# A change to a kernel

A Trainium2 kernel in Tile. Each change is traced through the code before it is run; then its result is given, and at the end why.

## The inputs

From the reference program:

~~~python
D_MODEL = 1024
BATCH = 1
SEQ = 512
DEPTH = 2
N_A = DEPTH // 2
N_B = DEPTH - N_A
Q_BLOCK = 128
RMS_EPS = 1e-6
FOX_HEADS = 16
FOX_HEAD_DIM = D_MODEL // FOX_HEADS
FOX_WIDTH = FOX_HEADS * FOX_HEAD_DIM
MLA_HEADS = 16
MLA_NOPE = 64
MLA_ROPE = 32
MLA_V = 64
KV_RANK = 4 * MLA_V
Q_RANK = 12 * MLA_V
ROPE_THETA = 10000.0
D_FF = ((8 * D_MODEL // 3 + 255) // 256) * 256
kernel_name = "yoco_fox_mla_hybrid"
_drawn_inputs = setup_inputs
def setup_inputs(seed: int = 0) -> dict:
    key = jax.random.key(seed)
    ks = jax.random.split(key, 24)
    def nrm(k, shape, fan_in):
        return jax.random.normal(k, shape, jnp.float32) * (fan_in ** -0.5)
    def gain(k, shape):
        return 1.0 + 0.02 * jax.random.normal(k, shape, jnp.float32)
    x = jax.random.normal(ks[0], (BATCH, SEQ, D_MODEL), jnp.float32)
    positions = jnp.broadcast_to(jnp.arange(SEQ, dtype=jnp.int32), (BATCH, SEQ))
    return {
        "x": x,
        "positions": positions,
        "attn_norm": gain(ks[1], (DEPTH, D_MODEL)),
        "ffn_norm": gain(ks[2], (DEPTH, D_MODEL)),
        "w_gate": nrm(ks[3], (DEPTH, D_MODEL, D_FF), D_MODEL),
        "w_up": nrm(ks[4], (DEPTH, D_MODEL, D_FF), D_MODEL),
        "w_down": nrm(ks[5], (DEPTH, D_FF, D_MODEL), D_FF),
        "fox_w_in": nrm(ks[6], (N_A, D_MODEL, 3 * FOX_WIDTH + FOX_HEADS), D_MODEL),
        "fox_b_f": 3.0 + 0.5 * jax.random.normal(ks[7], (N_A, FOX_HEADS), jnp.float32),
        "fox_w_o": nrm(ks[8], (N_A, FOX_WIDTH, D_MODEL), FOX_WIDTH),
        "kv_norm": gain(ks[9], (D_MODEL,)),
        "w_kv_a": nrm(ks[10], (D_MODEL, KV_RANK + MLA_ROPE), D_MODEL),
        "ckv_norm": gain(ks[11], (KV_RANK,)),
        "w_uk": nrm(ks[12], (KV_RANK, MLA_HEADS, MLA_NOPE), KV_RANK),
        "w_uv": nrm(ks[13], (KV_RANK, MLA_HEADS, MLA_V), KV_RANK),
        "mla_w_dq": nrm(ks[14], (N_B, D_MODEL, Q_RANK), D_MODEL),
        "cq_norm": gain(ks[15], (N_B, Q_RANK)),
        "mla_w_uq": nrm(ks[16], (N_B, Q_RANK, MLA_HEADS * (MLA_NOPE + MLA_ROPE)), Q_RANK),
        "mla_w_o": nrm(ks[17], (N_B, MLA_HEADS * MLA_V, D_MODEL), MLA_HEADS * MLA_V),
        "final_norm": gain(ks[18], (D_MODEL,)),
    }
def setup_inputs(seed=0):
    import zlib
    import numpy as np
    out = dict(_drawn_inputs(seed))
    spreads = {}
    factors = {'attn_norm': 4.637,
     'ffn_norm': 2.735,
     'kv_norm': 8.0,
     'ckv_norm': 8.0,
     'cq_norm': 8.0,
     'final_norm': 2.908}
    for name, (base, spread) in spreads.items():
        noise = np.random.default_rng([zlib.crc32(name.encode()), seed]).standard_normal(out[name].shape)
        drawn = base * np.exp(spread * noise) if base else spread * noise
        out[name] = __import__('jax').numpy.asarray(drawn.astype(out[name].dtype))
    for name, factor in factors.items():
        out[name] = (out[name] * factor).astype(out[name].dtype)
    return out
~~~

## The kernel

This version passes the check below. Parts that the changes do not touch are left out, as marked.

~~~python
import math
from contextlib import ExitStack
import concourse.bass as bass
import concourse.tile as tile
from concourse import mybir
from concourse.masks import make_identity
from concourse._compat import with_exitstack
F32 = mybir.dt.float32
F32R = mybir.dt.float32r
BF16 = mybir.dt.bfloat16
I32 = mybir.dt.int32
AF = mybir.ActivationFunctionType
ALU = mybir.AluOpType
AX = mybir.AxisListType
P = 128
S = 512
NB = S // P
D = 1024
KT = D // P
FF = 2816
FT = FF // P
H = 16
NPAIR = H // 2
HD = 64
FOXW = H * HD
NOPE = 64
ROPE = 32
QW = NOPE + ROPE
KVR = 256
QR = 768
QT = QR // P
EPS = 1e-6
BIG = 1e30
CH = 1152
RND = 1.5 * 2.0 ** 23
TWO_PI = 2.0 * math.pi
def _two_pi_parts():
    import numpy as np
    parts, rest = [], TWO_PI
    for _ in range(3):
        m, e = math.frexp(rest)
        p = math.floor(math.ldexp(m, 12)) * math.ldexp(1.0, e - 12)
        parts.append(float(np.float32(p)))
        rest -= p
    parts.append(float(np.float32(rest)))
    return parts
# ... lines 47 to 54 left out
):
    nc = tc.nc
    PE, ACT, DVE, POOL, SP = nc.tensor, nc.scalar, nc.vector, nc.gpsimd, nc.sync
    const = ctx.enter_context(tc.tile_pool(name="const", bufs=1))
    wp = ctx.enter_context(tc.tile_pool(name="wp", bufs=3))
    big = ctx.enter_context(tc.tile_pool(name="big", bufs=2))
    tmp = ctx.enter_context(tc.tile_pool(name="tmp", bufs=4))
    small = ctx.enter_context(tc.tile_pool(name="small", bufs=8))
    PS = bass.MemoryType.PSUM
    ps_mm = ctx.enter_context(tc.tile_pool(name="ps_mm", bufs=2, space=PS))
    ps_s = ctx.enter_context(tc.tile_pool(name="ps_s", bufs=3, space=PS))
    ps_t = ctx.enter_context(tc.tile_pool(name="ps_t", bufs=2, space=PS))
    ps_o = ctx.enter_context(tc.tile_pool(name="ps_o", bufs=1, space=PS))
    def bank(pool, name):
        return pool.tile([P, 512], F32, name=name, tag="bank")
    dense_i = [0]
    def dense_bank():
        dense_i[0] += 1
        return bank(ps_mm if dense_i[0] % 5 < 2 else ps_s, "dn")
    def tmp_tile(name):
        return tmp.tile([P, 512], F32, name=name, tag="tmp")
    def kslice(w, c0, c1, k0=0, k1=None):
        v = w.rearrange("(k p) c -> p k c", p=P)
        return v[:, k0:(v.shape[1] if k1 is None else k1), c0:c1]
    def plain(n, shared=False):
        def f(stage, hi, lo):
            for a in range(0, n, 512):
                b = min(a + 512, n)
                ACT.copy(out=hi[:, a:b], in_=stage[:, a:b])
                (POOL if shared and a else DVE).tensor_tensor(
                    out=lo[:, a:b], in0=stage[:, a:b], in1=hi.bitcast(F32)[:, a:b], op=ALU.subtract)
        return f
    def gained(nk, nc_, gcol):
        def f(stage, hi, lo):
            for k in range(nk):
                sl = slice(k * nc_, (k + 1) * nc_)
                ACT.activation(out=hi[:, sl], in_=stage[:, sl], func=AF.Copy, scale=gcol(k))
                DVE.scalar_tensor_tensor(out=lo[:, sl], in0=stage[:, sl], scalar=gcol(k),
                                         in1=hi.bitcast(F32)[:, sl], op0=ALU.mult, op1=ALU.subtract)
        return f
    ACT_QUEUE = ("uk", "uq", "uv")
# ... lines 96 to 99 left out
    def spec(key, dmas, split):
        specs.append((key, dmas, split))
    def _dma(i):
        st = wp.tile([P, CH], F32, name="wstage", tag="ws", bufs=2)
# ... lines 104 to 114 left out
    def _split(i):
        hi = wp.tile([P, CH], F32R, name="whi", tag="wh")
        lo = wp.tile([P, CH], F32R, name="wlo", tag="wl")
        specs[i][2](stages.pop(i), hi, lo)
        splits[i] = (hi, lo)
    def advance(i):
        while ctr["dma"] < min(i + 3, len(specs)):
            while ctr["split"] < ctr["dma"] - 1:
                _split(ctr["split"])
                ctr["split"] += 1
            _dma(ctr["dma"])
            ctr["dma"] += 1
        while ctr["split"] < min(i + 2, len(specs)):
            _split(ctr["split"])
            ctr["split"] += 1
    def getw(key):
        i = ctr["get"]
        assert specs[i][0] == key, (specs[i][0], key)
        advance(i)
        ctr["get"] += 1
        return splits.pop(i)
    FOX_PAIRS = [6, 7, 0, 1, 2, 3, 4, 5]
    FOX_QUADS = [3, 0, 1, 2]
    def spec_cols(key, w, c0, n=P, nk=KT, gain=None, shared=False):
        spec(key, [(0, (nk, n), kslice(w, c0, c0 + n))],
             plain(nk * n, shared) if gain is None else gained(nk, n, gain))
    w_in = fox_w_in[0]
    def spec_fox_qk(pp):
        spec_cols(("q", pp), w_in, pp * P, shared=True)
        spec_cols(("k", pp), w_in, FOXW + pp * P, shared=True)
    def spec_fox_v(qd):
        n = 272 if qd == 3 else 256
        for hf in range(2):
            c0 = 2 * FOXW + qd * 256
            spec(("v", qd, hf), [(0, (4, n), kslice(w_in, c0, c0 + n, 4 * hf, 4 * hf + 4))],
                 plain(4 * n, qd != 3))
# ... lines 151 to 161 left out
    def spec_ffn_up(l):
        for m in range(FT):
            spec_cols(("g", l, m), w_gate[l], m * P)
            spec_cols(("u", l, m), w_up[l], m * P)
    DK = [(0, 8), (8, 15), (15, 22)]
    spec_ffn_up(0)
    for m in range(KT):
        for k0, k1 in DK:
            spec(("d", 0, m, k0), [(0, (k1 - k0, P), kslice(w_down[0], m * P, (m + 1) * P, k0, k1))],
                 plain((k1 - k0) * P))
    gain_t = const.tile([P, P], F32, name="gain_t")
    def gcol(base):
        return lambda k: gain_t[:, base + k:base + k + 1]
    G_ATTN, G_FFN, G_KV, G_CKV, G_CQ = 0, 16, 32, 40, 42
    for hf in range(2):
        spec(("kva", hf), [(0, (4, KVR + ROPE), kslice(w_kv_a, 0, KVR + ROPE, 4 * hf, 4 * hf + 4))],
             gained(4, KVR + ROPE, gcol(G_KV + 4 * hf)))
    for m in range(QT):
        spec_cols(("dq", m), mla_w_dq[0], m * P, gain=gcol(G_ATTN + 8))
    uk_f = w_uk.rearrange("r h d -> r (h d)")
    uv_f = w_uv.rearrange("r h d -> r (h d)")
    def spec_uk(pp):
        spec_cols(("uk", pp), uk_f, pp * P, nk=2)
    def spec_uv(qd):
        spec_cols(("uv", qd), uv_f, qd * 256, n=256, nk=2)
    def spec_uq(qd):
        for hf_ in range(2):
            spec(("uq", qd, hf_), [(0, (3, 4 * QW), kslice(mla_w_uq[0], qd * 4 * QW, (qd + 1) * 4 * QW,
                                                          3 * hf_, 3 * hf_ + 3))], plain(3 * 4 * QW))
    spec_uk(0)
    spec_uq(0)
    spec_uv(0)
    for i in range(NPAIR):
        qd = i // 2
        if i % 2 == 0:
            spec_uk(i + 1)
            if qd < 3:
                spec_uq(qd + 1)
        elif qd < 3:
            spec_uk(i + 1)
            spec_uv(qd + 1)
    for m in range(KT):
        spec_cols(("mwo", m), mla_w_o[0], m * P)
    spec_ffn_up(1)
    for hf in range(2):
        for k in range(0, FT, 2):
            spec(("d1", hf, k), [(0, (2, 512), kslice(w_down[1], hf * 512, hf * 512 + 512, k, k + 2))], plain(1024))
    ident = const.tile([P, P], F32, name="ident")
# ... lines 210 to 212 left out
    def load_gains(base, src):
        ACT.dma_start(out=grow[base:base + src.shape[0], 0:P], in_=src)
    warm = tmp.tile([P, S], BF16, name="warm", tag="tmp")
    DVE.memset(warm, 0.0)
    idle = small.tile([P, 1], F32, name="idle", tag="idle", bufs=1)
    POOL.memset(idle, 0.0)
    def preload(func, after):
        ACT.activation(out=idle, in_=after, func=func, scale=0.0)
    preload(AF.Exp, idle)
    def gain_columns(lo, hi):
        pg = bank(ps_o, "pg")
        if lo == G_ATTN:
            for _ in range(9):
                PE.matmul(pg, lhsT=warm[:, 0:P], rhs=warm, start=True, stop=True)
        PE.transpose(pg[:, 0:P], grow[:, 0:P], ident)
        DVE.tensor_copy(out=gain_t[:, lo:hi], in_=pg[:, lo:hi])
    SP.dma_start(out=grow[0:16, 0:P], in_=attn_norm.rearrange("l (k p) -> (l k) p", p=P))
    xtok = big.tile([P, NB, D], F32, name="xtok", tag="big")
# ... lines 231 to 239 left out
    mask = const.tile([P, S], F32, name="mask")
# ... lines 241 to 243 left out
    ones = const.tile([P, 1], F32, name="ones")
    POOL.memset(ones, 1.0)
    h_all = const.tile([P, KT, S], F32, name="h_all")
    hT = [h_all[:, k, :] for k in range(KT)]
    class Rms:
        def __init__(self, n, width, eps=EPS):
            self.n, self.width, self.eps, self.i = n, width, eps, 0
            self.acc = tmp_tile("acc")
        def add(self, src):
            if self.i == 0:
                ACT.activation(out=self.acc, in_=src, func=AF.Square)
            else:
                sq = tmp_tile("sq")
                ACT.activation(out=sq, in_=src, func=AF.Square)
                (DVE if self.i == self.n - 1 else POOL).tensor_tensor(out=self.acc, in0=self.acc, in1=sq, op=ALU.add)
            self.i += 1
        def finish(self):
            ss = bank(ps_o, "ss")
            for b in range(NB):
                PE.matmul(ss[:, b:b + 1], lhsT=self.acc[:, b * P:(b + 1) * P], rhs=ones,
                          start=(b == 0), stop=(b == NB - 1))
            return rsqrt_col(ss[:, 0:NB], self.width)
    def rsqrt_col(ssum, width):
        v = small.tile([P, NB], F32, name="ms", tag="ms", bufs=2)
        y = small.tile([P, NB], F32, name="inv_col", tag="icol", bufs=4)
        t = small.tile([P, NB], F32, name="nt", tag="nt", bufs=2)
        DVE.tensor_scalar(out=v, in0=ssum, scalar1=1.0 / width, scalar2=EPS, op0=ALU.mult, op1=ALU.add)
        DVE.tensor_scalar(out=y.bitcast(I32), in0=v.bitcast(I32), scalar1=-0.5, scalar2=float(0x5F3759DF),
                          op0=ALU.mult, op1=ALU.add)
        DVE.tensor_scalar(out=v, in0=v, scalar1=-0.5, scalar2=None, op0=ALU.mult)
        for _ in range(3):
# ... lines 275 to 278 left out
    def to_row(col, scale=1.0):
        yb = tmp_tile("yb").rearrange("p (b c) -> p b c", b=NB)
        DVE.tensor_copy(out=yb, in_=col.rearrange("p (b o) -> p b o", o=1).broadcast_to([P, NB, P]))
        pr = bank(ps_o, "pr")
        for b in range(NB):
            PE.transpose(pr[:, b * P:(b + 1) * P], yb[:, b, :], ident)
        row = const.tile([P, S], F32, name="inv_row", tag="inv_row", bufs=2)
        ACT.activation(out=row, in_=pr, func=AF.Copy, scale=scale)
        return row
    def mm3(o, wh, wl, xh, xl, start, stop):
        PE.matmul(o, lhsT=wh, rhs=xh, start=start, stop=False)
        PE.matmul(o, lhsT=wh, rhs=xl, start=False, stop=False)
        PE.matmul(o, lhsT=wl, rhs=xh, start=False, stop=stop)
    def kview(t, n=P):
        return t[:, :(t.shape[1] // n) * n].rearrange("p (k c) -> p k c", c=n)
    def dense(o, wt, xs, ks, first, last):
        wh, wl = kview(wt[0]), kview(wt[1])
        for i, k in enumerate(ks):
            mm3(o, wh[:, k, :], wl[:, k, :], xs[:, 0, k, :], xs[:, 1, k, :],
                first and i == 0, last and i == len(ks) - 1)
    def gained_split(dst, k, src, g):
        if g is None:
            ACT.copy(out=dst[:, 0, k, :], in_=src)
            DVE.tensor_tensor(out=dst[:, 1, k, :], in0=src, in1=dst.bitcast(F32)[:, 0, k, :], op=ALU.subtract)
        else:
            ACT.activation(out=dst[:, 0, k, :], in_=src, func=AF.Copy, scale=g)
            DVE.scalar_tensor_tensor(out=dst[:, 1, k, :], in0=src, scalar=g, in1=dst.bitcast(F32)[:, 0, k, :],
                                     op0=ALU.mult, op1=ALU.subtract)
    def new_xs(name):
        return big.tile([P, 2, KT, S], F32R, name=name, tag="big")
    PT_A = [(0, 0), (0, 1), (0, 2), (0, 3)]
    PT_B = [(1, 1), (1, 2), (1, 3)]
    PT_C = [(3, 3), (2, 2), (2, 3)]
    PV_BLK = [(0, 4, 0), (1, 8, 1), (2, 2, 2), (3, 0, 2)]
    POFF = [0, 128, 384, 768]
    T_FIRST = ((PT_A, 4), (PT_B, 8))
    T_LAST = ((PT_C, 1),)
    class Attn:
        def __init__(self, pool):
            self.pool = pool
            self.pt = [pool.tile([P, 11 * P], F32R, name=f"pt{i}") for i in range(2)]
            for t in self.pt:
                POOL.memset(t.bitcast(F32)[:, 0:P], 0.0)
        def scores(self, passes):
            sA, sB, sC = (bank(ps_s, "s") for _ in range(3))
            self.views = []
            for qb, (t, off, n) in enumerate(((sA, 0, 256), (sA, 256, 256), (sB, 0, 384), (sC, 0, 512))):
                for i, (a, b) in enumerate(passes):
                    PE.matmul(t[:, off:off + n], lhsT=a[:, qb * P:(qb + 1) * P], rhs=b[:, 0:n],
                              start=(i == 0), stop=(i == len(passes) - 1))
                self.views.append(t[:, off:off + (qb + 1) * P])
        def softmax(self):
            self.p = self.pool.tile([P, 10 * P], F32, name="p", tag="p", bufs=1)
            ssum = small.tile([P, NB], F32, name="ssum", tag="ssum", bufs=2)
            nm = small.tile([P, NB], F32, name="nm", tag="nm", bufs=2)
            rs = small.tile([P, NB], F32, name="rs", tag="rs", bufs=2)
# ... lines 335 to 349 left out
        def transposes(self, which):
            for blks, c0 in which:
                t = bank(ps_o if blks is PT_C else ps_t, "t")
                for i, (kb, qb) in enumerate(blks):
                    PE.transpose(t[:, i * P:(i + 1) * P],
                                 self.p[:, POFF[qb] + kb * P:POFF[qb] + (kb + 1) * P], ident)
                n = len(blks) * P
                sl = slice(c0 * P, c0 * P + n)
                ACT.copy(out=self.pt[0][:, sl], in_=t[:, :n])
                DVE.tensor_tensor(out=self.pt[1][:, sl], in0=t[:, :n], in1=self.pt[0].bitcast(F32)[:, sl],
                                  op=ALU.subtract)
        def values(self, v, oraw, hb):
            o = bank(ps_o, "o")
            mms = [(kb, blk, q0, part) for kb, blk, q0 in PV_BLK for part in range(2)]
            for i, (kb, blk, q0, part) in enumerate(mms):
                n = S - q0 * P
                PE.matmul(o[:, q0 * P:S], lhsT=v(kb), rhs=self.pt[part][:, blk * P:blk * P + n],
                          start=(i == 0), stop=(i == len(mms) - 1))
            ot = tmp_tile("ot")
            ACT.copy(out=ot[0:64], in_=o[64:128])
            DVE.tensor_tensor(out=oraw[hb * 64:hb * 64 + 64], in0=o[0:64], in1=ot[0:64], op=ALU.add)
    def distribute(fills, steps, at):
        share = sum(c for c, _ in steps) / len(at)
        done = 0.0
        for c, f in steps:
            fills.setdefault(at[min(int((done + 0.5 * c) / share), len(at) - 1)], []).append(f)
            done += c
    def attention(att, order, passes, v, oT, fills):
        n_heads = 2 * len(order)
        att.scores(passes(0))
        att.softmax()
        for f in fills.get(-1, []):
            f()
        for n in range(n_heads):
            p, hb = divmod(n, 2)
            more = n + 1 < n_heads
            if more:
                att.scores(passes(n + 1))
            att.transposes(T_FIRST)
            att.transposes(T_LAST)
            if more:
                att.softmax()
            for f in fills.get(n, []):
                f()
            if hb == 0:
                oraw = tmp_tile("oraw")
            att.values(v(n), oraw, hb)
            if hb == 1:
                pp = order[p]
                ACT.copy(out=oT[:, 0, pp, :], in_=oraw)
                (POOL if more else DVE).tensor_tensor(
                    out=oT[:, 1, pp, :], in0=oraw, in1=oT.bitcast(F32)[:, 0, pp, :], op=ALU.subtract)
        for f in fills.get(n_heads, []):
            f()
    def out_step(prefix, opened, oT, order, m, c0, c1):
        def go():
            if m not in opened:
                opened[m] = getw((prefix, m)), bank(ps_mm if m < 2 else ps_s, "wo"), 0
            w, o, done = opened[m]
            dense(o, w, oT, order[c0:c1], done == 0, False)
            opened[m] = w, o, c1
        return go
    def v_unit(key, src, nk, halves, V, new_v, col, extra=None):
        steps = []
        st = {}
        n = 272 if extra else 256
        def go(hf, ks, b):
            if "w" not in st or st["hf"] != hf:
                st["w"] = getw(key(hf))
                st["hf"] = hf
                if not V:
                    V.extend(new_v())
            if hf == 0 and extra:
                st[b] = (dense_bank(), 0)
            elif hf == 0:
                st[b] = (st[b - 1][0] if b % 2 else bank(ps_mm, "vv"), (b % 2) * 256)
            wh = st["w"][0][:, :len(ks) * n].rearrange("p (k c) -> p k c", c=n)
            wl = st["w"][1][:, :len(ks) * n].rearrange("p (k c) -> p k c", c=n)
            t, off = st[b]
            first = hf == 0 and off == 0
            last = hf == halves - 1 and (extra or off == 256)
            for i, k in enumerate(ks):
                xh = src[:, 0, k, b * P:(b + 1) * P]
                xl = src[:, 1, k, b * P:(b + 1) * P]
                f, l = i == 0, i == len(ks) - 1
                PE.matmul(t[:, off:off + n], lhsT=xh, rhs=wh[:, i, :], start=first and f, stop=False)
                PE.matmul(t[:, off:off + n], lhsT=xh, rhs=wl[:, i, :], start=False, stop=False)
                PE.matmul(t[:, off:off + n], lhsT=xl, rhs=wh[:, i, :], start=False, stop=bool(last and l))
            if hf == halves - 1 and (extra or off == 256):
                for bb in ([b] if extra else [b - 1, b]):
                    tt, oo = st[bb]
                    for pr in range(2):
                        pv = tt[:, oo + pr * P:oo + (pr + 1) * P].rearrange("p (h d) -> p h d", h=2)
                        if col is None:
                            ACT.copy(out=V[pr][:, bb, :, 0:64], in_=pv)
                            DVE.tensor_tensor(out=V[pr][:, bb, :, 64:128], in0=pv,
                                              in1=V[pr].bitcast(F32)[:, bb, :, 0:64], op=ALU.subtract)
                        else:
                            c = col[:, bb:bb + 1]
                            ACT.activation(out=V[pr][:, bb, :, 0:64], in_=pv, func=AF.Copy, scale=c)
                            DVE.scalar_tensor_tensor(out=V[pr][:, bb, :, 64:128], in0=pv, scalar=c,
                                                     in1=V[pr].bitcast(F32)[:, bb, :, 0:64],
                                                     op0=ALU.mult, op1=ALU.subtract)
                    if extra:
                        extra(bb, tt[:, 256:272])
        per = nk // halves
        for hf in range(halves):
            for b in range(NB):
                ks = list(range(hf * per, (hf + 1) * per))
                steps.append((per * 3 * 0.109, lambda hf=hf, ks=ks, b=b: go(hf, ks, b)))
        return steps
    xs = new_xs("xs_fox")
    ssx = small.tile([P, NB, 2], F32, name="ssx", tag="ssx", bufs=1)
    xps = [ps_t, ps_t, ps_s, ps_s, ps_s, ps_o, ps_mm, ps_t]
    xbanks = []
    def keep(k):
        if k in (1, 2, 3, 4):
            DVE.tensor_copy(out=hT[k], in_=xbanks[k])
        else:
            ACT.copy(out=hT[k], in_=xbanks[k])
    def square(b):
        for hf in range(2):
            v = xtok[:, b, hf * 512:(hf + 1) * 512]
            jk = tmp_tile("junk")
            if b < 1:
                POOL.tensor_tensor(out=jk, in0=v, in1=v, op=ALU.mult)
                DVE.tensor_reduce(out=ssx[:, b, hf:hf + 1], in_=jk, axis=AX.X, op=ALU.add)
            else:
                ACT.activation(out=jk, in_=v, func=AF.Square, accum_out=ssx[:, b, hf:hf + 1])
    ET = mybir.EngineType
    with tc.manual_schedule(engines={ET.Activation, ET.DVE}):
# ... lines 481 to 497 left out
        sx = small.tile([P, NB], F32, name="sx", tag="ssum", bufs=2)
        DVE.tensor_tensor(out=sx, in0=ssx[:, :, 0], in1=ssx[:, :, 1], op=ALU.add)
        icol = rsqrt_col(sx, D)
        irow = to_row(icol)
    with ExitStack() as fx:
        fpool = fx.enter_context(tc.tile_pool(name="fox", bufs=1))
        qk = [fpool.tile([P, 4, S], F32R, name=f"qk{i}") for i in range(3)]
# ... lines 505 to 509 left out
        load_gains(G_CKV, ckv_norm.rearrange("(k p) -> k p", p=P))
        load_gains(G_CQ, cq_norm[0].rearrange("(k p) -> k p", p=P))
        gain_columns(G_FFN, G_CQ + QT)
        irow8 = fpool.tile([P, S], F32, name="irow8")
        POOL.tensor_scalar(out=irow8, in0=irow, scalar1=-HD ** -0.5, scalar2=1.0, op0=ALU.mult, op1=ALU.mult)
        bfr = fpool.tile([P, H], F32, name="bfr")
        ACT.dma_start(out=bfr, in_=fox_b_f.broadcast_to([P, H]))
        fl = fpool.tile([P, NB, H], F32, name="fl")
        frows = fpool.tile([P, S], F32R, name="frows")
        att = Attn(fpool)
        def vtiles():
            return [fpool.tile([P, NB, 2, P], F32R, name="v", tag="v", bufs=4) for _ in range(2)]
        def decay_rows(dst, head):
            fr = frows.bitcast(F32)
            SP.dma_start(out=dst[66:68, 2, :], in_=fr[head:head + 33:32, :])
            SP.dma_start(out=dst[64:66, 3, :], in_=fr[64 + head:64 + head + 33:32, :])
        def qk_units(pp, seq):
            steps = []
            for w, key in enumerate(("q", "k")):
                st = {}
                for c in range(4):
                    def go(c=c, w=w, key=key, st=st):
                        if c == 0:
                            st["w"] = getw((key, pp))
                            st["o"] = bank(ps_mm, "qkp")
                        dense(st["o"], st["w"], xs, [2 * c, 2 * c + 1], c == 0, c == 3)
                        if c == 3:
                            f = tmp_tile("qf")
                            DVE.tensor_tensor(out=f, in0=st["o"], in1=irow8 if w == 0 else irow, op=ALU.mult)
                            hl = fpool.tile([P, 2, S], F32R, name="hl", tag="hl", bufs=2)
                            ACT.copy(out=hl[:, 0, :], in_=f)
                            DVE.tensor_tensor(out=hl[:, 1, :], in0=f, in1=hl.bitcast(F32)[:, 0, :], op=ALU.subtract)
                            hf = hl.bitcast(F32)
                            for hb in range(2):
                                head = 2 * pp + hb
                                dst = qk[(2 * seq + hb) % 3].bitcast(F32)
                                r = slice(hb * 64, hb * 64 + 64)
                                if w == 0:
                                    SP.dma_start(out=dst[0:64, 0:3:2, :], in_=hf[r, 0:1, :].broadcast_to([64, 2, S]))
                                    SP.dma_start(out=dst[64:128, 0, :], in_=hf[r, 1, :])
                                else:
                                    SP.dma_start(out=dst[0:64, 1:4:2, :], in_=hf[r, :, :])
                                    SP.dma_start(out=dst[64:128, 1, :], in_=hf[r, 0, :])
                                    if seq:
                                        decay_rows(dst, head)
                    steps.append((6 * 0.216, go))
            return steps
        def run(steps):
            for _, f in steps:
                f()
        def fextra(b, ps):
            DVE.scalar_tensor_tensor(out=fl[:, b, :], in0=ps, scalar=icol[:, b:b + 1], in1=bfr,
                                     op0=ALU.mult, op1=ALU.add)
        def forget_rows():
            n = NB * H
            f2 = fl.rearrange("p b h -> p (b h)")
            w = [fpool.tile([P, n], F32, name=f"fw{i}") for i in range(4)]
# ... lines 567 to 589 left out
            def cumulate():
                pc = bank(ps_o, "pc")
                for b in range(NB):
                    PE.matmul(pc[:, b * P:S], lhsT=lfp[:, b, :], rhs=tri[:, 0:S - b * P], start=(b == 0), stop=(b == NB - 1))
                fh = tmp.tile([P, S], F32R, name="fh", tag="tmp")
                ACT.copy(out=fh, in_=pc)
                DVE.tensor_tensor(out=frows, in0=pc, in1=fh.bitcast(F32), op=ALU.subtract)
                for r in (0, 64):
                    ACT.copy(out=frows[r:r + 32], in_=pc[r:r + 32])
            return cumulate
        vts = {q: [] for q in range(4)}
# ... lines 601 to 611 left out
        oT = new_xs("oT_fox")
        wo_open = {}
        fills = {}
        for p in range(1, NPAIR):
            steps = qk_units(FOX_PAIRS[p], p)
            if p in (3, 5):
                qd = (p + 1) // 2
                steps += v_unit(lambda hf, q_=FOX_QUADS[qd]: ("v", q_, hf), xs, KT, 2, vts[qd], vtiles, icol)
            distribute(fills, steps, [-1, 0] if p == 1 else [2 * p - 3, 2 * p - 2])
        for at, m, c0, c1 in ((13, 0, 0, 6), (14, 1, 0, 6), (15, 0, 6, 7), (15, 1, 6, 7), (15, 2, 0, 2), (16, 2, 2, 5)):
            fills.setdefault(at, []).append(out_step("fwo", wo_open, oT, FOX_PAIRS, m, c0, c1))
        def fox_passes(n):
            t = qk[n % 3]
            return [(t[:, 0, :], t[:, 1, :]), (t[:, 2, :], t[:, 3, :])]
        attention(att, FOX_PAIRS, fox_passes,
                  lambda n: (lambda kb: vts[n // 4][n // 2 % 2][:, kb, n % 2, :]), oT, fills)
    def out_proj(prefix, oT, opened, ks, gain):
        xs2 = new_xs("xs")
        rms = Rms(KT, D)
        for m in range(KT):
            if m in opened:
                w, o, done = opened[m]
                dense(o, w, oT, ks[done:], False, True)
            else:
                w, o = getw((prefix, m)), dense_bank()
                dense(o, w, oT, ks, True, True)
            DVE.tensor_tensor(out=hT[m], in0=o, in1=hT[m], op=ALU.add)
            gained_split(xs2, m, hT[m], gain(m))
            rms.add(hT[m])
        return xs2, rms
    def ffn_in(l, xs2, rms, actA, actB, beside=None):
        def aview(m, part):
            return actA[:, part, m, :] if m < 8 else actB[:, part, m - 8, :]
# ... lines 645 to 669 left out
    xs, rms = out_proj("fwo", oT, wo_open, FOX_PAIRS, gcol(G_FFN))
    rope_c = const.tile([P, S], F32, name="rope_c")
    rope_s = const.tile([P, S], F32, name="rope_s")
    def rope_tables():
        pi_ = tmp.tile([P, S], I32, name="pi_", tag="tmp")
        ACT.dma_start(out=pi_, in_=positions.broadcast_to([P, S]))
        fr = small.tile([P, 1], F32, name="fr", tag="fr", bufs=1)
        ACT.dma_start(out=fr, in_=inv_freq)
        sg = small.tile([P, 1], F32, name="sg", tag="sg", bufs=1)
        c1, c2, c3, c4 = _two_pi_parts()
        r, n, nh = rope_s, rope_c, tmp_tile("nh")
        DVE.tensor_copy(out=r, in_=pi_)
        DVE.tensor_scalar(out=r, in0=r, scalar1=fr, scalar2=None, op0=ALU.mult)
        DVE.tensor_scalar(out=n, in0=r, scalar1=1.0 / TWO_PI, scalar2=RND, op0=ALU.mult, op1=ALU.add)
        DVE.tensor_scalar(out=n, in0=n, scalar1=RND, scalar2=None, op0=ALU.subtract)
        DVE.tensor_scalar(out=nh, in0=n, scalar1=RND * 2048.0, scalar2=RND * 2048.0, op0=ALU.add, op1=ALU.subtract)
        DVE.tensor_tensor(out=n, in0=n, in1=nh, op=ALU.subtract)
# ... lines 687 to 689 left out
        DVE.tensor_scalar(out=r, in0=r, scalar1=math.pi - 1e-6, scalar2=-math.pi + 1e-6, op0=ALU.min, op1=ALU.max)
        DVE.tensor_scalar(out=n, in0=r, scalar1=-1.0, scalar2=None, op0=ALU.mult)
        DVE.tensor_tensor(out=n, in0=n, in1=r, op=ALU.min)
        DVE.tensor_scalar(out=n, in0=n, scalar1=math.pi / 2, scalar2=None, op0=ALU.add)
# ... lines 694 to 698 left out
        DVE.tensor_scalar(out=rope_s, in0=rope_s, scalar1=sg, scalar2=None, op0=ALU.mult)
    SWAP = [(i + 16) % 32 for i in range(32)]
    with ExitStack() as fx:
        actA = new_xs("actA0")
        ap = fx.enter_context(tc.tile_pool(name="act0", bufs=1))
        actB = ap.tile([P, 2, FT - 8, S], F32R, name="actB0")
        aview = ffn_in(0, xs, rms, actA, actB)
        rope_tables()
        xs = new_xs("xs_mla")
        rms = Rms(KT, D)
        for m in range(KT):
            o = dense_bank()
            for k0, k1 in DK:
                w = getw(("d", 0, m, k0))
                wh, wl = kview(w[0]), kview(w[1])
                for k in range(k0, k1):
                    mm3(o, wh[:, k - k0, :], wl[:, k - k0, :], aview(k, 0), aview(k, 1), k == 0, k == FT - 1)
            DVE.tensor_tensor(out=hT[m], in0=o, in1=hT[m], op=ALU.add)
            gained_split(xs, m, hT[m], None)
            rms.add(hT[m])
    with ExitStack() as fx:
        mp = fx.enter_context(tc.tile_pool(name="mla", bufs=1))
        qk = [mp.tile([P, 4, S], F32R, name=f"mqk{i}") for i in range(3)]
        kr = mp.tile([P, S], F32R, name="kr")
        att = Attn(mp)
        cc = big.tile([P, 2, KT, S], F32R, name="cc", tag="big")
        def mvt():
            return [mp.tile([P, NB, 2, P], F32R, name="mv", tag="mv", bufs=3) for _ in range(2)]
        kvb = [dense_bank() for _ in range(NB)]
        for hf in range(2):
            w = getw(("kva", hf))
            wh, wl = kview(w[0], KVR + ROPE), kview(w[1], KVR + ROPE)
            for b in range(NB):
                o = kvb[b][:, 0:KVR + ROPE]
                for i in range(4):
                    xh = xs[:, 0, 4 * hf + i, b * P:(b + 1) * P]
                    xl = xs[:, 1, 4 * hf + i, b * P:(b + 1) * P]
                    PE.matmul(o, lhsT=xh, rhs=wh[:, i, :], start=(hf == 0 and i == 0), stop=False)
                    PE.matmul(o, lhsT=xh, rhs=wl[:, i, :], start=False, stop=False)
                    PE.matmul(o, lhsT=xl, rhs=wh[:, i, :], start=False, stop=(hf == 1 and i == 3))
            if hf == 0:
                hcol = rms.finish()
        hrow = to_row(hcol)
        cf = mp.tile([P, 2, S], F32, name="ckv", tag="hl", bufs=3)
        ckv = cf.rearrange("p t (b c) -> p (t b) c", c=KVR)
        kro = tmp_tile("kro").rearrange("p (b c) -> p b c", b=NB)
        ssk = small.tile([P, NB], F32, name="ssk", tag="ssk", bufs=1)
        for b in range(NB):
            ACT.activation(out=ckv[:, b, :], in_=kvb[b][:, 0:KVR], func=AF.Copy, scale=hcol[:, b:b + 1])
            DVE.tensor_scalar(out=kro[:, b, 0:ROPE], in0=kvb[b][:, KVR:KVR + ROPE], scalar1=hcol[:, b:b + 1],
                              scalar2=None, op0=ALU.mult)
            jk = tmp_tile("junk")
            ACT.activation(out=jk[:, 0:KVR], in_=ckv[:, b, :], func=AF.Square, accum_out=ssk[:, b:b + 1])
        ccol = rsqrt_col(ssk, KVR)
        preload(AF.Exp, ccol[:, 0:1])
        for b in range(NB):
            POOL.tensor_scalar(out=ckv[:, b, :], in0=ckv[:, b, :], scalar1=ccol[:, b:b + 1], scalar2=1.0,
                               op0=ALU.mult, op1=ALU.mult)
        def feature_major():
            t = bank(ps_o, "kt")
            for b in range(NB):
                PE.transpose(t[0:ROPE, b * P:(b + 1) * P], kro[:, b, 0:ROPE], ident)
            krf = tmp_tile("krf")
            ACT.copy(out=krf[0:ROPE], in_=t[0:ROPE])
            for m in range(2):
                t = bank(ps_t, "ct")
                for b in range(NB):
                    PE.transpose(t[:, b * P:(b + 1) * P], ckv[:, b, m * P:(m + 1) * P], ident)
                gained_split(cc, 6 + m, t, gcol(G_CKV)(m))
            rope_keys(krf)
        def rope_keys(krf):
            r = slice(0, ROPE)
            sw = tmp_tile("sw")
            DVE.stream_shuffle(sw[r], krf[r], SWAP)
            POOL.tensor_tensor(out=sw[r], in0=sw[r], in1=rope_s[r], op=ALU.mult)
            DVE.tensor_tensor(out=krf[r], in0=krf[r], in1=rope_c[r], op=ALU.mult)
            DVE.tensor_tensor(out=krf[r], in0=krf[r], in1=sw[r], op=ALU.add)
            krs = mp.tile([P, 2, S], F32R, name="krs", tag="rr", bufs=1)
            ACT.copy(out=krs[r, 0, :], in_=krf[r])
            DVE.tensor_tensor(out=krs[r, 1, :], in0=krf[r], in1=krs.bitcast(F32)[r, 0, :], op=ALU.subtract)
            for q in range(2):
                SP.dma_start(out=kr.bitcast(F32)[q * 64:(q + 1) * 64, :],
                             in_=krs.bitcast(F32)[r, q:q + 1, :].broadcast_to([ROPE, 2, S]))
        for m in range(QT):
            w = getw(("dq", m))
            o = dense_bank()
            dense(o, w, xs, range(KT), True, True)
            if m == 0:
                rq = Rms(QT, QR)
            if m == 1:
                feature_major()
            c = tmp_tile("cq")
            DVE.tensor_tensor(out=c, in0=o, in1=hrow, op=ALU.mult)
            gained_split(cc, m, c, gcol(G_CQ)(m))
            rq.add(c)
        state = {}
        early = [ps_mm, ps_s, ps_s, ps_o]
        def mbank(name):
            return bank(early.pop(0) if early else ps_mm, name)
        def k_unit(pp):
            def go():
                w = getw(("uk", pp))
                o = mbank("uk")
                wh, wl = kview(w[0]), kview(w[1])
                for k in range(2):
                    mm3(o, wh[:, k, :], wl[:, k, :], cc[:, 0, 6 + k, :], cc[:, 1, 6 + k, :], k == 0, k == 1)
                hl = mp.tile([P, 2, S], F32R, name="hl", tag="hl", bufs=3)
                ACT.copy(out=hl[:, 0, :], in_=o)
                DVE.tensor_tensor(out=hl[:, 1, :], in0=o, in1=hl.bitcast(F32)[:, 0, :], op=ALU.subtract)
                for hb in range(2):
                    dst = qk[(2 * pp + hb) % 3].bitcast(F32)
                    r = slice(hb * 64, hb * 64 + 64)
                    src = hl.bitcast(F32)[r].rearrange("p (o t) c -> p o t c", o=1).broadcast_to([64, 2, 2, S])
                    SP.dma_start(out=dst[:, 1:3, :], in_=src)
            return [(6 * 0.216, go)]
        def to_heads(pp):
            hl, rr = state[("q", pp)].bitcast(F32), state["rr"].bitcast(F32)
            for hb in range(2):
                dst = qk[(2 * pp + hb) % 3].bitcast(F32)
                j = (2 * pp + hb) % 4
                for q in range(2):
                    SP.dma_start(out=dst[q * 64:(q + 1) * 64, 3, :], in_=rr[j * ROPE:(j + 1) * ROPE])
                SP.dma_start(out=dst[:, 0, :], in_=hl[hb * 64:hb * 64 + 64])
        def uq_unit(qd, t, done):
            st = {}
            def go(c):
                if c == 0:
                    st["o"] = mbank("uq")
                if ("uq", qd, c) not in state:
                    state["uq", qd, c] = getw(("uq", qd, c))
                w = state["uq", qd, c]
                wh = w[0].rearrange("p (k c) -> p k c", k=3)
                wl = w[1].rearrange("p (k c) -> p k c", k=3)
                for j in range(3):
                    k = 3 * c + j
                    mm3(st["o"], wh[:, j, t * P:(t + 1) * P], wl[:, j, t * P:(t + 1) * P],
                        cc[:, 0, k, :], cc[:, 1, k, :], k == 0, k == QT - 1)
                if c == 1:
                    done(st["o"])
            return [(9 * 0.216, lambda c=c: go(c)) for c in range(2)]
        def nope_unit(qd, t):
            pp = 2 * qd + t
            def done(o):
                f = tmp_tile("qf")
                DVE.tensor_tensor(out=f, in0=o, in1=state["qrow"], op=ALU.mult)
                hl = mp.tile([P, 2, S], F32R, name="hl", tag="hl", bufs=3)
                ACT.copy(out=hl[:, 0, :], in_=f)
                DVE.tensor_tensor(out=hl[:, 1, :], in0=f, in1=hl.bitcast(F32)[:, 0, :], op=ALU.subtract)
                state[("q", pp)] = hl
            return uq_unit(qd, t, done)
        def rope_unit(qd):
            def done(o):
                raw = tmp_tile("qr")
                ACT.copy(out=raw, in_=o)
                sw = tmp_tile("sw")
                DVE.stream_shuffle(sw, raw, SWAP)
                POOL.tensor_tensor(out=sw, in0=sw, in1=rope_s, op=ALU.mult)
                DVE.tensor_tensor(out=raw, in0=raw, in1=rope_c, op=ALU.mult)
                DVE.tensor_tensor(out=raw, in0=raw, in1=sw, op=ALU.add)
                rr = mp.tile([P, 2, S], F32R, name="rr", tag="rr", bufs=1)
                ACT.copy(out=rr[:, 0, :], in_=raw)
                DVE.tensor_tensor(out=rr[:, 1, :], in0=raw, in1=rr.bitcast(F32)[:, 0, :], op=ALU.subtract)
                state["rr"] = rr
            return uq_unit(qd, 2, done)
        def uv_unit(qd, V):
            return v_unit(lambda hf: ("uv", qd), cc[:, :, 6:8, :], 2, 1, V, mvt, None)
        vts = {q: [] for q in range(4)}
        rope0 = rope_unit(0)
        run(k_unit(0) + rope0[:1])
        qrow = to_row(rq.finish(), -QW ** -0.5)
        state["qrow"] = qrow
        DVE.tensor_tensor(out=rope_s, in0=rope_s, in1=qrow, op=ALU.mult)
        DVE.tensor_tensor(out=rope_c, in0=rope_c, in1=qrow, op=ALU.mult)
        run(rope0[1:])
        run(nope_unit(0, 0))
        to_heads(0)
        run(uv_unit(0, vts[0]) + nope_unit(0, 1))
        oT = new_xs("oT_mla")
        wo_open = {}
        fills = {}
        steps_f = lambda steps: [f for _, f in steps]
        for p in range(1, NPAIR):
            qd = p // 2
            steps = [(0.0, lambda p=p: to_heads(p))] + k_unit(p)
            if p == 7:
                fills[11] = steps_f(steps) + fills[11]
                break
            if p % 2 == 1:
# ... lines 887 to 896 left out
        for at, m, c0, c1 in ((12, 0, 0, 4), (13, 0, 4, 6), (13, 1, 0, 2), (14, 1, 2, 6), (15, 0, 6, 7), (15, 1, 6, 7),
                              (15, 2, 0, 2), (16, 2, 2, 5)):
            fills.setdefault(at, []).append(out_step("mwo", wo_open, oT, range(NPAIR), m, c0, c1))
        def mla_passes(n):
            t = qk[n % 3]
            return [(t[:, 0, :], t[:, 1, :]), (t[:, 0, :], t[:, 2, :]), (t[:, 3, :], kr)]
        attention(att, list(range(NPAIR)), mla_passes,
                  lambda n: (lambda kb: vts[n // 4][n // 2 % 2][:, kb, n % 2, :]), oT, fills)
    xs, rms = out_proj("mwo", oT, wo_open, range(NPAIR), gcol(G_FFN + 8))
    with ExitStack() as fx:
        actA = new_xs("actA1")
        ap = fx.enter_context(tc.tile_pool(name="act1", bufs=1))
        actB = ap.tile([P, 2, FT - 8, S], F32R, name="actB1")
        def token_major(m):
            k = m - 4
            if k not in range(KT):
                return
            t = bank(ps_t, "ht")
            for b in range(NB):
                PE.transpose(t[:, b * P:(b + 1) * P], hT[k][:, b * P:(b + 1) * P], ident)
            ACT.copy(out=hT[k], in_=t)
        aview = ffn_in(1, xs, rms, actA, actB, token_major)
        fn = ap.tile([P, D], F32, name="fn")
        ACT.dma_start(out=fn, in_=final_norm.rearrange("(o d) -> o d", o=1).broadcast_to([P, D]))
        ssf = small.tile([P, NB, 2], F32, name="ssf", tag="ssx", bufs=1)
        root = small.tile([P, NB], F32, name="root", tag="root", bufs=1)
        rows = [h_all[:, hf * 4:hf * 4 + 4, :] for hf in range(2)]
        fnv = fn.rearrange("p (f a c) -> p f a c", f=2, a=4)
        for hf in range(2):
            banks = [dense_bank() for _ in range(NB)]
            J = 3
# ... lines 928 to 954 left out
            for b in range(NB if hf == 1 else 0):
                v = rows[hf][:, :, b * P:(b + 1) * P]
                r = root[:, b:b + 1]
                ms = small.tile([P, 1], F32, name="ms1", tag="ms1", bufs=2)
                t1 = small.tile([P, 1], F32, name="t1", tag="t1", bufs=2)
# ... lines 960 to 973 left out
_INS = ['x', 'positions', 'attn_norm', 'ffn_norm', 'w_gate', 'w_up', 'w_down', 'fox_w_in', 'fox_b_f', 'fox_w_o',
        'kv_norm', 'w_kv_a', 'ckv_norm', 'w_uk', 'w_uv', 'mla_w_dq', 'cq_norm', 'mla_w_uq', 'mla_w_o', 'final_norm']
def _inv_freq():
    import numpy as np
    f = (10000.0 ** (-np.arange(16, dtype=np.float64) * 2.0 / 32.0)).astype(np.float32)
    return np.ascontiguousarray(np.tile(f, 8).reshape(P, 1))
def kernel(**inputs):
# ... lines 981 to 990 left out
    for name, a in host.items():
        arrays[f"in_{name}"] = a
        args.append(nc.dram_tensor(f"in_{name}", a.shape, mybir.dt.from_np(a.dtype), kind="ExternalInput").ap())
    args.append(nc.dram_tensor("out_0", (1, S, D), F32, kind="ExternalOutput").ap())
# ... lines 995 to 999 left out
~~~

## The check

Each version is built for the chip and then run in the instruction-level simulator with its race detector on. The run must end, and the outputs must be finite and agree with the reference within bounds. A version can fail by a data race, a semaphore race, a deadlock, NaN or inf, wrong values, a read of memory that it has not written, or a refusal by the build. The simulator fills memory that was never written with NaN and refuses most reads of bytes that still belong to an earlier tile. Tile gives a tile its slot at its first write; tiles of one tag take their slots in the order in which the code first writes them, while other ready work may be reordered; a deadlock over slots is found when the kernel is built. The race detector takes semaphore waits and drains, with what follows from them, as order. Queue order serves between TensorE's matmuls and transposes, except in the row-tile case below; on another engine it does not order a compute instruction's write after an earlier compute instruction's read, whatever the distance. It also counts as data races, when nothing orders them, two engines on one PSUM bank and 32-partition quadrant, reads included; two matmuls from different row tiles of one tiling mode into one bank and quadrant; and two Pool instructions in which different Q7 cores both read or both write the same 16 partitions, the cores being counted from each operand's start partition. A wait on an engine's compute instruction covers its earlier compute instructions. Most reads of SBUF or PSUM bytes last written under another tensor's name are refused, padding included.

## Change 1, to the kernel above

~~~diff
--- before.py
+++ after.py
@@ -173,11 +173,11 @@
     def gcol(base):
         return lambda k: gain_t[:, base + k:base + k + 1]
     G_ATTN, G_FFN, G_KV, G_CKV, G_CQ = 0, 16, 32, 40, 42
+    for m in range(QT):
+        spec_cols(("dq", m), mla_w_dq[0], m * P, gain=gcol(G_ATTN + 8))
     for hf in range(2):
         spec(("kva", hf), [(0, (4, KVR + ROPE), kslice(w_kv_a, 0, KVR + ROPE, 4 * hf, 4 * hf + 4))],
              gained(4, KVR + ROPE, gcol(G_KV + 4 * hf)))
-    for m in range(QT):
-        spec_cols(("dq", m), mla_w_dq[0], m * P, gain=gcol(G_ATTN + 8))
     uk_f = w_uk.rearrange("r h d -> r (h d)")
     uv_f = w_uv.rearrange("r h d -> r (h d)")
     def spec_uk(pp):
@@ -188,8 +188,8 @@
         for hf_ in range(2):
             spec(("uq", qd, hf_), [(0, (3, 4 * QW), kslice(mla_w_uq[0], qd * 4 * QW, (qd + 1) * 4 * QW,
                                                           3 * hf_, 3 * hf_ + 3))], plain(3 * 4 * QW))
+    spec_uq(0)
     spec_uk(0)
-    spec_uq(0)
     spec_uv(0)
     for i in range(NPAIR):
         qd = i // 2
@@ -436,20 +436,21 @@
                 PE.matmul(t[:, off:off + n], lhsT=xh, rhs=wl[:, i, :], start=False, stop=False)
                 PE.matmul(t[:, off:off + n], lhsT=xl, rhs=wh[:, i, :], start=False, stop=bool(last and l))
             if hf == halves - 1 and (extra or off == 256):
-                for bb in ([b] if extra else [b - 1, b]):
+                if col is None:
+                    for pr in range(2):
+                        pv = t.rearrange("p (b r h d) -> p r b h d", b=2, r=2, h=2)[:, pr]
+                        bs = slice(b - 1, b + 1)
+                        ACT.copy(out=V[pr][:, bs, :, 0:64], in_=pv)
+                        DVE.tensor_tensor(out=V[pr][:, bs, :, 64:128], in0=pv,
+                                          in1=V[pr].bitcast(F32)[:, bs, :, 0:64], op=ALU.subtract)
+                for bb in ([] if col is None else [b] if extra else [b - 1, b]):
                     tt, oo = st[bb]
-                    for pr in range(2):
-                        pv = tt[:, oo + pr * P:oo + (pr + 1) * P].rearrange("p (h d) -> p h d", h=2)
-                        if col is None:
-                            ACT.copy(out=V[pr][:, bb, :, 0:64], in_=pv)
-                            DVE.tensor_tensor(out=V[pr][:, bb, :, 64:128], in0=pv,
-                                              in1=V[pr].bitcast(F32)[:, bb, :, 0:64], op=ALU.subtract)
-                        else:
-                            c = col[:, bb:bb + 1]
-                            ACT.activation(out=V[pr][:, bb, :, 0:64], in_=pv, func=AF.Copy, scale=c)
-                            DVE.scalar_tensor_tensor(out=V[pr][:, bb, :, 64:128], in0=pv, scalar=c,
-                                                     in1=V[pr].bitcast(F32)[:, bb, :, 0:64],
-                                                     op0=ALU.mult, op1=ALU.subtract)
+                    pv = tt[:, oo:oo + 256].rearrange("p (h d) -> p h d", h=4)
+                    c = col[:, bb:bb + 1]
+                    ACT.activation(out=V[0][:, bb, :, 0:64], in_=pv, func=AF.Copy, scale=c)
+                    DVE.scalar_tensor_tensor(out=V[0][:, bb, :, 64:128], in0=pv, scalar=c,
+                                             in1=V[0].bitcast(F32)[:, bb, :, 0:64],
+                                             op0=ALU.mult, op1=ALU.subtract)
                     if extra:
                         extra(bb, tt[:, 256:272])
         per = nk // halves
@@ -518,7 +519,7 @@
         frows = fpool.tile([P, S], F32R, name="frows")
         att = Attn(fpool)
         def vtiles():
-            return [fpool.tile([P, NB, 2, P], F32R, name="v", tag="v", bufs=4) for _ in range(2)]
+            return [fpool.tile([P, NB, 4, P], F32R, name="v", tag="v", bufs=2)]
         def decay_rows(dst, head):
             fr = frows.bitcast(F32)
             SP.dma_start(out=dst[66:68, 2, :], in_=fr[head:head + 33:32, :])
@@ -624,7 +625,7 @@
             t = qk[n % 3]
             return [(t[:, 0, :], t[:, 1, :]), (t[:, 2, :], t[:, 3, :])]
         attention(att, FOX_PAIRS, fox_passes,
-                  lambda n: (lambda kb: vts[n // 4][n // 2 % 2][:, kb, n % 2, :]), oT, fills)
+                  lambda n: (lambda kb: vts[n // 4][0][:, kb, n % 4, :]), oT, fills)
     def out_proj(prefix, oT, opened, ks, gain):
         xs2 = new_xs("xs")
         rms = Rms(KT, D)
@@ -724,6 +725,18 @@
         cc = big.tile([P, 2, KT, S], F32R, name="cc", tag="big")
         def mvt():
             return [mp.tile([P, NB, 2, P], F32R, name="mv", tag="mv", bufs=3) for _ in range(2)]
+        for m in range(QT):
+            w = getw(("dq", m))
+            o = dense_bank()
+            dense(o, w, xs, range(KT), True, True)
+            if m == 0:
+                hcol = rms.finish()
+                hrow = to_row(hcol)
+                rq = Rms(QT, QR)
+            c = tmp_tile("cq")
+            DVE.tensor_tensor(out=c, in0=o, in1=hrow, op=ALU.mult)
+            gained_split(cc, m, c, gcol(G_CQ)(m))
+            rq.add(c)
         kvb = [dense_bank() for _ in range(NB)]
         for hf in range(2):
             w = getw(("kva", hf))
@@ -736,9 +749,7 @@
                     PE.matmul(o, lhsT=xh, rhs=wh[:, i, :], start=(hf == 0 and i == 0), stop=False)
                     PE.matmul(o, lhsT=xh, rhs=wl[:, i, :], start=False, stop=False)
                     PE.matmul(o, lhsT=xl, rhs=wh[:, i, :], start=False, stop=(hf == 1 and i == 3))
-            if hf == 0:
-                hcol = rms.finish()
-        hrow = to_row(hcol)
+        qcol = rq.finish()
         cf = mp.tile([P, 2, S], F32, name="ckv", tag="hl", bufs=3)
         ckv = cf.rearrange("p t (b c) -> p (t b) c", c=KVR)
         kro = tmp_tile("kro").rearrange("p (b c) -> p b c", b=NB)
@@ -766,6 +777,10 @@
                     PE.transpose(t[:, b * P:(b + 1) * P], ckv[:, b, m * P:(m + 1) * P], ident)
                 gained_split(cc, 6 + m, t, gcol(G_CKV)(m))
             rope_keys(krf)
+            rope_rows()
+        def rope_rows():
+            DVE.tensor_tensor(out=rope_s, in0=rope_s, in1=state["qrow"], op=ALU.mult)
+            DVE.tensor_tensor(out=rope_c, in0=rope_c, in1=state["qrow"], op=ALU.mult)
         def rope_keys(krf):
             r = slice(0, ROPE)
             sw = tmp_tile("sw")
@@ -773,28 +788,18 @@
             POOL.tensor_tensor(out=sw[r], in0=sw[r], in1=rope_s[r], op=ALU.mult)
             DVE.tensor_tensor(out=krf[r], in0=krf[r], in1=rope_c[r], op=ALU.mult)
             DVE.tensor_tensor(out=krf[r], in0=krf[r], in1=sw[r], op=ALU.add)
-            krs = mp.tile([P, 2, S], F32R, name="krs", tag="rr", bufs=1)
-            ACT.copy(out=krs[r, 0, :], in_=krf[r])
-            DVE.tensor_tensor(out=krs[r, 1, :], in0=krf[r], in1=krs.bitcast(F32)[r, 0, :], op=ALU.subtract)
+            krs = [tmp.tile([P, 1, S], F32R, name="krs", tag="tmp") for _ in range(2)]
+            ACT.copy(out=krs[0][r, 0, :], in_=krf[r])
+            DVE.tensor_tensor(out=krs[1][r, 0, :], in0=krf[r], in1=krs[0].bitcast(F32)[r, 0, :], op=ALU.subtract)
             for q in range(2):
                 SP.dma_start(out=kr.bitcast(F32)[q * 64:(q + 1) * 64, :],
-                             in_=krs.bitcast(F32)[r, q:q + 1, :].broadcast_to([ROPE, 2, S]))
-        for m in range(QT):
-            w = getw(("dq", m))
-            o = dense_bank()
-            dense(o, w, xs, range(KT), True, True)
-            if m == 0:
-                rq = Rms(QT, QR)
-            if m == 1:
-                feature_major()
-            c = tmp_tile("cq")
-            DVE.tensor_tensor(out=c, in0=o, in1=hrow, op=ALU.mult)
-            gained_split(cc, m, c, gcol(G_CQ)(m))
-            rq.add(c)
+                             in_=krs[q].bitcast(F32)[r].broadcast_to([ROPE, 2, S]))
         state = {}
         early = [ps_mm, ps_s, ps_s, ps_o]
         def mbank(name):
             return bank(early.pop(0) if early else ps_mm, name)
+        qrow = to_row(qcol, -QW ** -0.5)
+        state["qrow"] = qrow
         def k_unit(pp):
             def go():
                 w = getw(("uk", pp))
@@ -849,7 +854,10 @@
         def rope_unit(qd):
             def done(o):
                 raw = tmp_tile("qr")
-                ACT.copy(out=raw, in_=o)
+                if qd == 0:
+                    DVE.tensor_tensor(out=raw, in0=o, in1=state["qrow"], op=ALU.mult)
+                else:
+                    ACT.copy(out=raw, in_=o)
                 sw = tmp_tile("sw")
                 DVE.stream_shuffle(sw, raw, SWAP)
                 POOL.tensor_tensor(out=sw, in0=sw, in1=rope_s, op=ALU.mult)
@@ -863,16 +871,10 @@
         def uv_unit(qd, V):
             return v_unit(lambda hf: ("uv", qd), cc[:, :, 6:8, :], 2, 1, V, mvt, None)
         vts = {q: [] for q in range(4)}
-        rope0 = rope_unit(0)
-        run(k_unit(0) + rope0[:1])
-        qrow = to_row(rq.finish(), -QW ** -0.5)
-        state["qrow"] = qrow
-        DVE.tensor_tensor(out=rope_s, in0=rope_s, in1=qrow, op=ALU.mult)
-        DVE.tensor_tensor(out=rope_c, in0=rope_c, in1=qrow, op=ALU.mult)
-        run(rope0[1:])
-        run(nope_unit(0, 0))
+        run(nope_unit(0, 0) + rope_unit(0))
         to_heads(0)
-        run(uv_unit(0, vts[0]) + nope_unit(0, 1))
+        feature_major()
+        run(nope_unit(0, 1) + k_unit(0) + uv_unit(0, vts[0]))
         oT = new_xs("oT_mla")
         wo_open = {}
         fills = {}
~~~

### Trace

1. Hunks in diff order.
 - `dq` specs move ahead of `kva`; `spec_uq(0)` moves ahead of `spec_uk(0)`.
 - `v_unit` evacuation: the `col is None` path copies one bank for both blocks; the `col` path writes one 4-head tile `V[0]`.
 - `vtiles`: one `[P, NB, 4, P]` tile, tag "v", `bufs=2`; the fox value lambda indexes `[0][:, kb, n % 4, :]`.
 - The MLA `dq` loop moves before `kva`, with `hcol`, `hrow`, `rq` made at m=0; `qcol` follows `kva` (`ps_o`, tags `tmp`, `icol`, `inv_row`).
 - `rope_rows()` is called at the end of `feature_major`; `krs` becomes two tag-"tmp" tiles.
 - `qrow` is made earlier; `rope_unit(0)` multiplies by `qrow` itself.
 - New run order: nope(0,0), rope(0), `to_heads(0)`, `feature_major`, nope(0,1), uk, uv.

2. Does `getw` still meet its key assertion? Specs after the down weights: dq0..dq5, kva0, kva1, uq00, uq01, uk0, uv0, then uk1 and so on. Calls: dq loop 0..5, kva loop 0..1, `nope_unit(0,0)` takes uq00 at c=0 and uq01 at c=1. `rope_unit(0)` and `nope_unit(0,1)` find both in `state`; then uk0, then uv0. The sequences agree. The later loop is not altered.

3. Are the cached uq weights kept long enough? Tags "wh" and "wl" have 3 slots. At `getw(uq01)`, index i, `advance` splits through i+1 = uk0, so the slots hold uq00, uq01, uk0. The next split, uv0, comes at `getw(uk0)`, after nope(0,0), rope(0) and nope(0,1) have all been coded. Its wait is on earlier readers only, so no slot cycle forms. `_dma` is partly left out; its calls go through the same counters.

4. Gains for the prefetched dq: `gcol(G_ATTN + 8)` reads columns 8..15 of `gain_t`. The first `gain_columns(G_ATTN, ...)` call is in lines left out; the unchanged dq specs need the same columns, and moving two specs earlier still leaves them prefetched near the end of the layer 0 down loop, after the fox block.

5. MLA value evacuation. `t` has 512 columns; `"p (b r h d) -> p r b h d"` with b=r=h=2 gives d=64, and `[:, pr]` leaves `[P, 2, 2, 64]` at column b*256 + pr*128 + h*64. The old form read `oo + pr*P + h*64` with oo = 0 or 256: the same columns. For b=1, `bs` is 0:2; for b=3, 2:4. The output `V[pr][:, bs, :, 0:64]` has the same shape. Is it legal? Three free dimensions on each operand fit the three 3-D patterns which the Trainium skill's page on DVE scalar operands states for this layout, and only `pv` is in PSUM. Both blocks share `t`, since odd b takes `st[b - 1][0]`, and the evacuation follows the stop at off=256. The ACT and DVE reads of one bank are ordered by Tile.

6. Do the "mv" slots still go round with `bufs=3`? The first writes are `V[0]`, then `V[1]`, as before; only block order inside each differs. No new wait arises.

7. Fox value tile. Size: 4*4*128*4 = 8 KiB times 2 slots, against 4 KiB times 4, so space is equal. Head column h*64 in `tt[:, oo:oo+256]` goes to `V[0][:, bb, h]`; the read uses n % 4, which equals 2*(n//2 % 2) + n % 2. Heads match. With `extra`, oo=0 for each b and `[b]` is evacuated.

8. The coarser tile could deadlock: quad index 2 needs the slot of `vts[0]`, read through head 3. `distribute` for p=3 has at=[3, 4]: eight qk steps cost 10.368, eight v steps 10.464, share 10.416. The last qk midpoint 9.72 falls in 3; the first v midpoint 11.02 falls in 4. `fills[4]` runs after `values(3)`, so the write waits on coded work only. For p=5, v lands in `fills[8]`, after `values(7)`. The slot question is answered by these numbers. How quads 0 and 1 are started is in left-out lines.

9. dq loop and PSUM. `dense_bank` cycles 2 `ps_mm` and 3 `ps_s` banks, so any four consecutive `kvb` banks fit. dq0's bank waits for `hrow`, whose chain uses `ps_o`: ss, then pr. The code order on PE is dq0, ss, transposes, dq1. Nothing in that chain needs dq1's result. `cc` takes its "big" slot after actA0's last reader; xs_mla remains live through kva, and `oT_mla` is written later.

10. Small tiles. "icol" (4): fox, ffn0 (its row is in left-out `ffn_in`), hcol, qcol, ccol; a fifth takes the long-dead fox column. hcol survives to the `kvb` evacuation. "inv_row" (2): hrow, then qrow takes a dead row.

11. "tmp" (4 slots). In the dq loop: acc, cq, sq, at most one further cq. acc ends at `qcol`. Then kro is held to `feature_major`, while junk, yb, qf, qr and sw rotate in three slots; rope(0) needs qr and sw together. In `feature_major`, kro ends at the transposes, krf is then written, and the peak is at most krf, sw, krs0, krs1 = 4. sw ends at the add in any case. It fits.

12. "hl" (3): cf, hl(0,0), hl(0,1), k hl. cf ends at the ct transposes, coded before hl(0,1). "rr" now serves only `rope_unit`; `to_heads(0)` and later `to_heads(1)` read it as before.

13. `krs[q].bitcast(F32)[r]` is `[32, 1, 512]`, broadcast to `[32, 2, 512]`, the same shape as `krs[r, q:q+1, :]`. Only the 32 written partitions are read, under the same tile's name.

14. Rope arithmetic: is any table scaled twice or too early? rope(0) uses unscaled tables on `o * qrow`; the shuffle moves partitions and `qrow` depends on the token only, so the product equals the old one. `rope_keys` uses unscaled tables, then `rope_rows` scales once, and later quads use `ACT.copy` with scaled tables. The Pool read of `rope_s` before the DVE rewrite is a write-after-read that Tile orders. `state["qrow"]` is set before `feature_major` is called.

15. Data availability: nope and rope read `cc` planes 0..5, from the dq loop; uk and uv read 6 and 7, written in `feature_major`, which precedes them. `kr` is written before `scores(0)`. `early` hands out `ps_mm`, `ps_s`, `ps_s`, `ps_o`; `ps_o` use is ss, pr, kt, then uk, in code order.

16. Weighing: no printed line yields a fault. The riskiest new access is the 8 KiB fox value slot reused by quad index 2, closed by the v steps landing in `fills[4]` after `values(3)`. Next is the in-place scaling of the rope tables, closed by its place after `rope_keys(krf)`. A pass is forecast; the remaining risk lies in lines not shown.

Verdict before the run: it passes the check (chance of passing: 90 in 100).

### Result

The version passed the check.

## Why change 1 passed

A near version deadlocked:

~~~text
DeadlockException: Deadlock detected!
Tile krs_6002 (needed by I-6003, InstTensorCopy from kernel.py::792) is waiting for a slot of tag 'rr' of pool 'mla' (bufs=1); all of that tag's slots are held by rr_5967.
Tile s_6204 (needed by I-6207, InstMatmult from kernel.py::327) is waiting for a slot of tag 'bank' of pool 'ps_s' (bufs=3); all of that tag's slots are held by s_6094, s_6095, s_6096.
Tile hl_6372 (needed by I-6373, InstTensorCopy from kernel.py::811) is waiting for a slot of tag 'hl' (without tag= or offset=, a tile's tag is its name) of pool 'mla' (bufs=3); all of that tag's slots are held by hl_6030, hl_6154, hl_6281.
[cut]
~~~

From that version to this one:

~~~diff
--- before.py
+++ after.py
@@ -789,10 +789,10 @@
             DVE.tensor_tensor(out=krf[r], in0=krf[r], in1=rope_c[r], op=ALU.mult)
             DVE.tensor_tensor(out=krf[r], in0=krf[r], in1=sw[r], op=ALU.add)
-            krs = mp.tile([P, 2, S], F32R, name="krs", tag="rr", bufs=1)
-            ACT.copy(out=krs[r, 0, :], in_=krf[r])
-            DVE.tensor_tensor(out=krs[r, 1, :], in0=krf[r], in1=krs.bitcast(F32)[r, 0, :], op=ALU.subtract)
+            krs = [tmp.tile([P, 1, S], F32R, name="krs", tag="tmp") for _ in range(2)]
+            ACT.copy(out=krs[0][r, 0, :], in_=krf[r])
+            DVE.tensor_tensor(out=krs[1][r, 0, :], in0=krf[r], in1=krs[0].bitcast(F32)[r, 0, :], op=ALU.subtract)
             for q in range(2):
                 SP.dma_start(out=kr.bitcast(F32)[q * 64:(q + 1) * 64, :],
-                             in_=krs.bitcast(F32)[r, q:q + 1, :].broadcast_to([ROPE, 2, S]))
+                             in_=krs[q].bitcast(F32)[r].broadcast_to([ROPE, 2, S]))
         state = {}
         early = [ps_mm, ps_s, ps_s, ps_o]
~~~

The riskiest place is where the key-rope pair `krs` gets its slot. Change 1 runs `rope_unit(0)` before `feature_major()`, so `rr` is written first. Both `to_heads(0)` and `to_heads(1)` read it, and the latter is coded only in the attention fills.

The near version kept `krs = mp.tile(... tag="rr", bufs=1)`. The message says `krs_6002` waits for tag 'rr', held by `rr_5967`. From the code, the cycle likely closes so: `rr` is free only after `to_heads(1)`. That call writes `qk[(2 * pp + hb) % 3]`, which for pp=1, hb=1 is `qk[0]`, after head 0's scores have read it. Those scores read `kr` through `(t[:, 3, :], kr)`, and `kr` is filled from `krs`. The waits on `s_6204` and `hl_6372` look like consequences.

This version uses `tmp.tile([P, 1, S], F32R, name="krs", tag="tmp")` twice, so `krs` no longer needs the `rr` slot. At most krf, sw and the two `krs` tiles are held of four slots.

In the kernel before the change, `krs` came in the dq loop at `if m == 1`, before `rr`; its last readers were the `kr` DMAs.

That the one 'rr' slot is held by `rr_5967` comes from the message; that it is held until `to_heads(1)`, its last reader, is read from the code.

On a chip. No chip run of this version is shown, and a pass in the simulator leaves that open.

The trace in hindsight. Steps 11 and 12 decided it: "'rr' now serves only `rope_unit`", and the `tmp` peak is at most four of four. Step 12 did not follow why `krs` had to leave `rr`, that is, the path through `to_heads(1)`, `qk[0]` and `kr`; step 16 ranked the fox value slot first instead. Recounted: 10.368, 10.464, 10.416, 9.72 and 11.022 in step 8 hold.

Steps 3, 4, 8 and 10 touch left-out lines (`_dma`, the first `gain_columns` call, the start of quads 0 and 1, `ffn_in`) and say so. The pass settles for the check the four-head value tile, the merged evacuation and the `tmp` rotation.

To carry over. When a change reorders the writers of a one-slot tag, follow the earlier tile to its last reader, and check whether that reader must wait, through other buffers, for what the later tile produces.
